# A change to a kernel

A Trainium2 kernel in raw Bass. Each change is traced through the code before it is run; then its result is given, and at the end why.

## The inputs

From the reference program:

~~~python
D_MODEL = 1024
BATCH = 1
SEQ = 2048
DEPTH = 1
DEC_BATCH = 8
DEC_SEQ = 8
PAST_LEN = 16384
PAGE_SIZE = 128
N_MEM = 256
MIX_WIDTH = 2 * D_MODEL
ML_WIDTH = D_MODEL
ML_HEADS = 4
ML_HEAD_DIM = ML_WIDTH // ML_HEADS
CONV_CH = D_MODEL // 2
CONV_K = 3
XA_WIDTH = D_MODEL // 2
XA_HEADS = 4
XA_HEAD_DIM = XA_WIDTH // XA_HEADS
CHUNK = 64
EPS = 1e-6
IN_SIZES = [ML_WIDTH] * 5 + [ML_HEADS, ML_HEADS] + [CONV_CH] * 4 + [XA_WIDTH] * 2
IN_COLS = sum(IN_SIZES)
kernel_name = "hybrid_mlstm_shortconv_memxattn_step"
_drawn_inputs = setup_inputs
def setup_inputs(seed: int = 0) -> dict:
    key = jax.random.key(seed)
    ks = jax.random.split(key, 20)
    nrm = jax.random.normal
    f32 = jnp.float32
    x_prompt = nrm(ks[0], (BATCH, SEQ, D_MODEL), f32)
    x_sample = nrm(ks[1], (DEC_BATCH, DEC_SEQ, D_MODEL), f32)
    state_mlstm_C = 0.05 * nrm(ks[2], (DEPTH, DEC_BATCH, ML_HEADS, ML_HEAD_DIM, ML_HEAD_DIM), f32)
    state_mlstm_n = 0.5 * nrm(ks[3], (DEPTH, DEC_BATCH, ML_HEADS, ML_HEAD_DIM), f32)
    state_mlstm_m = jax.random.uniform(ks[4], (DEPTH, DEC_BATCH, ML_HEADS), f32, 0.0, 4.0)
    state_conv = 0.5 * nrm(ks[5], (DEPTH, DEC_BATCH, CONV_K - 1, CONV_CH), f32)
    cache_mem_k = nrm(ks[6], (DEPTH, DEC_BATCH, N_MEM, XA_HEADS, XA_HEAD_DIM), f32)
    cache_mem_v = nrm(ks[7], (DEPTH, DEC_BATCH, N_MEM, XA_HEADS, XA_HEAD_DIM), f32)
    mem_prompt = nrm(ks[8], (BATCH, N_MEM, D_MODEL), f32)
    g_norm = 1.0 + 0.05 * nrm(ks[9], (DEPTH, D_MODEL), f32)
    w_in = nrm(ks[10], (DEPTH, D_MODEL, IN_COLS), f32) * D_MODEL ** -0.5
    forget_bias = jnp.tile(jnp.linspace(3.0, 6.0, ML_HEADS, dtype=f32), (DEPTH, 1))
    b_if = jnp.concatenate([0.1 * nrm(ks[11], (DEPTH, ML_HEADS), f32),
                            forget_bias + 0.1 * nrm(ks[12], (DEPTH, ML_HEADS), f32)], axis=-1)
    g_head = 1.0 + 0.05 * nrm(ks[13], (DEPTH, ML_WIDTH), f32)
    conv_w = nrm(ks[14], (DEPTH, CONV_K, CONV_CH), f32) * CONV_K ** -0.5
    conv_b = 0.02 * nrm(ks[15], (DEPTH, CONV_CH), f32)
    g_mem = 1.0 + 0.05 * nrm(ks[16], (DEPTH, D_MODEL), f32)
    w_mem_kv = nrm(ks[17], (DEPTH, D_MODEL, 2 * XA_WIDTH), f32) * D_MODEL ** -0.5
    w_out = nrm(ks[18], (DEPTH, MIX_WIDTH, D_MODEL), f32) * MIX_WIDTH ** -0.5
    g_final = 1.0 + 0.05 * nrm(ks[19], (D_MODEL,), f32)
    return {"x_prompt": x_prompt, "x_sample": x_sample,
            "state_mlstm_C": state_mlstm_C, "state_mlstm_n": state_mlstm_n,
            "state_mlstm_m": state_mlstm_m, "state_conv": state_conv,
            "cache_mem_k": cache_mem_k, "cache_mem_v": cache_mem_v,
            "mem_prompt": mem_prompt,
            "g_norm": g_norm, "w_in": w_in, "b_if": b_if, "g_head": g_head,
            "conv_w": conv_w, "conv_b": conv_b, "g_mem": g_mem, "w_mem_kv": w_mem_kv,
            "w_out": w_out, "g_final": g_final}
def setup_inputs(seed=0):
    import zlib
    import numpy as np
    out = dict(_drawn_inputs(seed))
    spreads = {}
    factors = {'g_head': 2.912, 'conv_b': 8.0, 'cache_mem_k': 3.737, 'cache_mem_v': 2.917}
    for name, (base, spread) in spreads.items():
        noise = np.random.default_rng([zlib.crc32(name.encode()), seed]).standard_normal(out[name].shape)
        drawn = base * np.exp(spread * noise) if base else spread * noise
        out[name] = __import__('jax').numpy.asarray(drawn.astype(out[name].dtype))
    for name, factor in factors.items():
        out[name] = (out[name] * factor).astype(out[name].dtype)
    return out
~~~

## The kernel

This version passes the check below. Parts that the changes do not touch are left out, as marked.

~~~python
from contextlib import ExitStack
import concourse.bass as bass
from concourse import mybir
F32 = mybir.dt.float32
F32R = mybir.dt.float32r
ALU = mybir.AluOpType
ACT = mybir.ActivationFunctionType
AX = mybir.AxisListType
P = 128
D = 1024
KD = D // P
T = 2048
DB, DT = 8, 8
TS = DB * DT
TT = T + TS
NT = T // P
H = 4
HD = 256
# ... lines 19 to 27 left out
KM = 8
SQ = 32
# ... lines 30 to 37 left out
def wait(eng, sem, value):
    if isinstance(value, int) and value <= 0:
        return
    eng.wait_ge(sem, value)
def layer(nc, x_prompt, x_sample, st_C, st_n, st_m, st_conv, mem_k, mem_v, mem_prompt,
          g_norm, w_in, b_if, g_head, conv_w, conv_b, g_mem, w_mem_kv, w_out, g_final,
# ... lines 44 to 46 left out
    with ctx:
        S, X, M = (Semaphores(nc, stage) for stage in ("proj", "attend", "recur"))
        ctx.enter_context(nc.allow_non_contiguous_dma(reason="small states and gates change their layout"))
        def dram(name, shape):
            return nc.dram_tensor(name, shape, F32, kind="Internal").ap()
        def sb(c, name, shape, dt=F32, side="left"):
            return c.enter_context(nc.sbuf_tensor(name, shape, dt, side=side))
        w = dict(
            qk=dram("scr_qk", (16, P, TT)), xa=dram("scr_xa", (8, P, TT)), vo=dram("scr_vo", (16, P, TS)), vob=dram("scr_vob", (3, T // SQ, SQ, SQ, SQ)), z=dram("scr_z", (8, P, TT)),
# ... lines 56 to 62 stand in the diff
        ident = sb(ctx, "ident", [P, P])
        columns = gate_columns(lambda *a: sb(ctx, *a))
        def overlay(at, name, shape, dt=F32):
# ... lines 66 to 70 left out
        raw = sb(ctx, "raw", [P, KD, 512])
        work = sb(ctx, "work", [P, 2112])
        xf = overlay(0, "xf", [P, 7, 4, HALF])
        wide = overlay(0, "m_wide", [P, 8 * D])
        syhl = overlay(4 * D, "m_s_y", [P, 8, 2, TS], F32R)
        convw = sb(ctx, "convw", [P, 2, 4, D], F32R)
        yh, yl = (overlay(137216 + 4 * D * i, name, [P, KM, P], F32R) for i, name in enumerate(("out_yh", "out_yl")))
        block = ctx.enter_context(nc.Block())
        with ExitStack() as c01:
            wstage = sb(c01, "wstage", [P, D])
            spare = sb(c01, "spare", [P, 640])
            xh = sb(c01, "xh", [P, 7, 4, HALF], F32R)
            with ExitStack() as c:
                sb(c, "xl_front", [P, 28 * HALF - (SLOTS + 2) * D])
                rows = sb(c, "rows", [P, SLOTS, D])
# ... lines 86 to 92 stand in the diff
        nT = sb(ctx, "nT", [P, 2, DB * H])
        mask, smask = sb(ctx, "mask", [P, P]), sb(ctx, "smask", [P, 4 * DT])
        sb(ctx, "shift", [P, 24])
# ... lines 96 to 99 left out
        attend(nc, block, S, X, overlay, bank, w, ident, raw, work, convw, area, nT, mask, smask, kv, late_w, res, yh, yl, wmh, wml,
               work[:, 2104:2112], mem_k, mem_v, mv_prompt, w_out, x_prompt, x_sample, st_n)
        recur(nc, block, X, M, overlay, bank, w, ident, raw, last_y, work, wide, syhl, area, nT, mask, smask, columns, late_w, res, yh, yl,
# ... lines 103 to 112 left out
def row_bcast(v, n):
    return v.partition_broadcast(n)
HALF = 352
PASS = 2 * HALF
PASSES = TT // PASS
ROW_TILES = [[(PASS * s + max(0, P * i - 64 * (s == 1)), 64 if i == (5, 0, 5)[s] else P) for i in range(6)]
# ... lines 119 to 121 left out
HOME = {(0, 0): A11, (0, 1): A12, (1, 0): S3, (1, 1): A22}
def pieces(s, tile):
    a, n = ROW_TILES[s][tile]
    at = a - PASS * s
    out = []
    for half in range(2):
        lo, hi = max(at, HALF * half), min(at + n, HALF * (half + 1))
        if lo < hi:
            out.append((half, lo - HALF * half, hi - lo, lo - at))
    return out
def x_rows(x_prompt, x_sample, s, tile):
    a, n = ROW_TILES[s][tile]
    return x_prompt[0, a:a + n, :] if a < T else x_sample.rearrange("b t d -> (b t) d")
NR = 8
SLOTS = 7
# ... lines 137 to 139 left out
         ("v", 2), ("z", 1), ("v", 3), ("z", 2), ("o", 0), ("z", 3), ("o", 1), ("zx", 0), ("o", 2), ("zx", 1),
         ("o", 3), ("qx", 0), ("qx", 1)]
PAIRS = [job for job in ORDER if job[0] != "gate"]
# ... lines 143 to 149 stand in the diff
def pair_weights(w_in, kind, i):
    rows = w_in[0].rearrange("(k p) n -> p k n", p=P)
    if kind in ("u", "cv"):
        first, second = {"u": (1, 2), "cv": (0, 3)}[kind]
        return [(slice(P * j, P * (j + 1)), rows[:, :, COL_CV + a * CC + P * i:COL_CV + a * CC + P * (i + 1)])
                for j, a in enumerate((first, second))]
    at = FIRST_COLUMN[kind] + 2 * P * i
    return [(slice(0, 2 * P), rows[:, :, at:at + 2 * P])]
# ... lines 158 to 165 left out
class Counts:
    def __init__(self):
        blocks = pairs = convs = 0
        last = [0] * 7
        loads, stores = [0, 0], [[0, 0], [0, 0]]
        posts = [0, 0]
        self.block, self.pair, self.free, self.loaded, self.stored, self.posted, self.convs = [], [], [], [], [], [], []
# ... lines 173 to 204 left out
    if kind == "qk":
        return 1 if i < 4 else 5
    return (4 + (s == PASSES - 1)) if kind in ("v", "o") else 1
# ... lines 208 to 214 stand in the diff
    gcol = gmem[:, 0:KD]
    wraw = raw_pairs(raw)
    wt = sb("wt", [P, 3, 4, P])
    wh, wl = sb("wh", [P, 7, 4, P], F32R), sb("wl", [P, 7, 4, P], F32R)
    snap = sb("snap", [P, 4, HALF])
# ... lines 220 to 225 stand in the diff
    kvs = work[:, 0:2048].rearrange("p (i n) -> p i n", i=4)
    mkT = xin[:, :].rearrange("p (h s) -> p h s", h=H)
    ss1, sd1, rs1 = (sb(n, [P, NR]) for n in ("ss1", "sd1", "rs1"))
    eps = sb("eps", [P, 1])
    ss = sb("ss2", [P, 6, 2])
    ms = sb("ms2", [P, 6])
    rs = sb("rs2", [P, 6])
    mhalf = sb("mhalf", [P, 1])
    gall = sb("gall", [P, 15, 8])
    graw, gd = gall[:, 0:KD], gall[:, KD:12]
# ... lines 236 to 239 left out
    cst = small[:, 24:88].rearrange("p (b w j) -> p b w j", b=DB, w=2)
    keep = sb("keep", [P, 4, 2])
    cnew = sb("cnew", [P, 1 + DB, 2, 4])
    us = sb("us", [P, DB, 10])
    bif = sb("bif", [P, 1])
    R96 = H * NT + H * DB
    gi, gf, gF, gt, gz, gw = (sb(n, [R96, P]) for n in ("gi", "gf", "gF", "gt", "gz", "gw"))
    gi2, gf2 = gF, gw
    gm = sb("gm1", [R96, 1])
    fl, gl, mn, mprev = (sb(n, [H, NT]) for n in ("fl", "gl", "mn", "mprev"))
    ut = work[:, 0:PASS + 2]
    yc = work[:, PASS + 2:2 * PASS + 2]
    th = (work[:, 0:PASS], work[:, PASS + 2:2 * PASS + 2])
    thc = sb("thc", [P, PASS])
    crow = thc[0:72, 0:P]
    srow = gt[0:88, :]
    gst = work[:, 0:HALF]
    N = len(JOBS)
    G = 2 * UNITS_A_PASS + 1
    CN = COUNTS
    LAST_U = JOBS.index((PASSES - 1, "u", 3))
    mkT0, q0, yc0 = (work[:, a:b].rearrange("p (h t) -> p h t", h=4) for a, b in WORK_PARTS)
    pr0 = wstage[:, :].rearrange("p (h t) -> p h t", h=H)
    mx0, nb0, sums0, rsum0 = (work[:, 2048 + H * i:2048 + H * (i + 1)] for i in range(4))
# ... lines 264 to 267 left out
    def backs(u, kh):
        src = bank[2 * (u % 2) + kh].ap().rearrange("p (k n) -> p k n", k=4)
# ... lines 270 to 287 left out
    def turned_tile(q, after):
        s, at = q // UNITS_A_PASS, place(q) - after
        return at // EVERY if s < PASSES - 1 and at >= 0 and at % EVERY == 0 and at // EVERY < 6 else None
    def dest(q, n):
        s, kind, i = JOBS[q]
        c = slice(PASS * s, PASS * (s + 1))
        to, at = {"qk": (w["qk"], 2 * i), "z": (w["z"], 2 * i),
                  "qx": (w["xa"], 2 * i), "zx": (w["xa"], 4 + 2 * i), "cv": (w["yc"], i)}[kind]
        return to[at + n, :, c]
    def store_squares(sp, q, n, sem):
        s, kind, i = JOBS[q]
        f, made = 2 * (i % 4) + n, stage[:, CN.pair[q] % 2, n, :]
        groups = (min(T, PASS * (s + 1)) - PASS * s) // SQ
        to = w["vob"][("v", "o", "qk").index(kind), PASS // SQ * s:PASS // SQ * s + groups]
        for b in range(4):
            sp.dma_start(to[:, :, 4 * f + b, :].rearrange("g i j -> i g j"),
                         made[SQ * b:SQ * (b + 1), 0:SQ * groups].rearrange("p (g j) -> p g j", j=SQ)).then_inc(sem, 16)
        if s == PASSES - 1 and kind != "qk":
            sp.dma_start(w["vo"][8 * (kind == "o") + f], made[:, SQ * groups:PASS]).then_inc(sem, 16)
    def outputs(q):
        p = CN.pair[q] % 2
        return [[stage[:, p, n, HALF * half:HALF * (half + 1)] for half in range(2)] for n in range(2)]
    def before_write(eng, q, n):
        r = CN.pair[q]
# ... lines 312 to 319 stand in the diff
            wait(sp, S["x_turned"], u - SLOTS + 1)
            wait(sp, S["rows_squared"], u - SLOTS + 1)
            src = mem_prompt[0, u * P:(u + 1) * P, :] if u < 2 else x_rows(x_prompt, x_sample, 0, u - 2)
            sp.dma_start(rows[:row_count(u), u % SLOTS, :], src).then_inc(S[f"rows_loaded{u % SLOTS}"], 16)
# ... lines 324 to 330 left out
        sp.dma_start(gx[:, :], row_bcast(g_norm[0], P)).then_inc(S["gain_loaded"], 16)
# ... lines 332 to 343 left out
        for half in range(2):
            sp.dma_start(bif[64 * half:64 * half + 8, :], b_if[0].rearrange("(a b) -> a b", b=1)).then_inc(S["bif_loaded"], 16)
# ... lines 346 to 380 left out
                    store_squares(sp, q, n, S[f"stored{p}{n}"])
        def load_x(q):
            i = turned_tile(q, LOADS)
# ... lines 384 to 393 stand in the diff
                r = H * NT + h * DB
                yield tile[r:r + DB, 0:DT], d[h, T:TT].rearrange("(b t) -> b t", t=DT)
        gate_stores = [0]
        def gate_chain(q):
            at = q - G
            if at == 3:
                sp.wait_ge(S["gate_out"], 64 * PASSES)
                sp.wait_ge(S["gate_set"], 5)
                for tile, row in ((gi, 0), (gf, H), (gi2, 8), (gf2, 8 + H)):
                    for part, d in by_head(w["gate"][row:row + H], tile):
                        sp.dma_start(part, d).then_inc(S["gate_loaded"], 16)
                for h in range(H):
                    r = H * NT + h * DB
                    sp.dma_start(gm[r:r + DB, :], st_m[0, :, h:h + 1]).then_inc(S["gate_loaded"], 16)
            if at == 11:
                sp.wait_ge(S["gate_scanned"], 1)
                sp.dma_start(w["last"][0:1, :].rearrange("a r -> r a"), gF[0:H * NT, P - 1:P]).then_inc(S["last_stored"], 16)
                sp.dma_start(w["last"][1:2, :].rearrange("a r -> r a"), gt[0:H * NT, P - 1:P]).then_inc(S["last_stored"], 16)
            if at == 12:
                sp.wait_ge(S["last_stored"], 32)
                sp.dma_start(fl[:, :], w["last"][0].rearrange("(h c) -> h c", h=H)).then_inc(S["last_loaded"], 16)
                sp.dma_start(gl[:, :], w["last"][1].rearrange("(h c) -> h c", h=H)).then_inc(S["last_loaded"], 16)
            if at == 15:
                sp.wait_ge(S["m_ready"], 1)
                sp.dma_start(m_prompt.rearrange("a b h -> h (a b)"), mn[:, NT - 1:NT]).then_inc(S["gate_stored"], 16)
                sp.dma_start(w["mprev"].rearrange("(h c) -> h c", h=H), mprev[:, :]).then_inc(S["mprev_stored"], 16)
# ... lines 420 to 425 left out
            if at in tables:
# ... lines 427 to 431 left out
                if name == "negr":
                    for h in range(H):
                        r = H * NT + h * DB
                        sp.dma_start(m_sample[0, :, h:h + 1], gF[r:r + DB, DT - 1:DT]).then_inc(S["gate_stored"], 16)
                        gate_stores[0] += 1
                if name == "a":
                    sp.dma_start(w["wc"].rearrange("(r a) -> r a", a=1), gf[:, P - 1:P]).then_inc(S["wc_stored"], 16)
            if at == 23:
                sp.wait_ge(S["wc_stored"], 16)
                sp.dma_start(columns["wcb"][:, :], row_bcast(w["wc"][0:H * NT], P)).then_inc(S["decay_loaded"], 16)
# ... lines 442 to 446 left out
        def conv_weight(q):
            k = (q - G - 1) // 6
            if q > G and (q - G) % 6 == 1 and k < 4:
                wait(sp, S["wc_low"], k)
                sp.dma_start(wstage[:, :], w_out[0, (KM + k) * P:(KM + k + 1) * P, :]).then_inc(S["wstage_loaded"], 16)
        def next_stage(q):
            if q == N - 2:
                sp.wait_ge(S["post"], CN.posts)
                sources = (w["mkT"], w["xa"][0:H, :, 0:P].rearrange("f p t -> p f t"), w["yc"][:, :, 0:P].rearrange("f p t -> p f t"))
                for (a, b), src in zip(WORK_PARTS, sources):
                    sp.dma_start(work[:, a:b].rearrange("p (h t) -> p h t", h=4), src).then_inc(X["first_inputs"], 16)
            if q >= N - 2:
                p = CN.pair[q] % 2
                sp.wait_ge(S["w_low"], CN.block[q] + 7)
# ... lines 461 to 466 stand in the diff
        sp.dma_start(srow[24:88, :], st_conv[0].rearrange("b w (j p) -> (b w j) p", p=P)).then_inc(S["small_loaded"], 16)
        for q in range(N):
# ... lines 469 to 474 stand in the diff
            conv_states(q)
            conv_weight(q)
# ... lines 477 to 485 left out
    @block.gpsimd
    def _(pool):
        pool.memset(eps[:, :], EPS).then_inc(S["eps_ready"], 1)
        pool.memset(ident[:, :], 0.0).then_inc(S["ident_zero"], 1)
# ... lines 490 to 519 left out
        def rstd(q):
# ... lines 521 to 523 left out
            s = q // UNITS_A_PASS
            pool.wait_ge(S["x_squared"], 2 * (6 * s + i) + 2)
# ... lines 526 to 533 left out
            sync(pool.tensor_scalar(ms[:, c], ms[:, c], 1.0 / D, EPS, ALU.mult, ALU.add))
            pool.tensor_tensor(rs[:, c], ms[:, c], mhalf[:, :], ALU.pow).then_inc(S["x_rstd"], 1)
        def sums(q):
# ... lines 537 to 546 stand in the diff
                             (S4, A12, S2, ALU.subtract))[at]
            pool.tensor_tensor(xf[:, out], xf[:, a], xf[:, b], op).then_inc(S["s_made"], 1)
        combine(0)
# ... lines 550 to 556 left out
    @block.tensor
    def _(pe):
        def product(q, b, out, first):
            pe.wait_ge(S["w_low"], CN.block[q] + b + 1)
            if place(q) == 0:
                pe.wait_ge(S["x_low"], 7 * (q // UNITS_A_PASS) + b + 1)
            for k in range(4):
                pe.matmul(out, wh[:, b, k, :], xh[:, b, k, :], start=(first and k == 0), stop=False, skip_group_check=True)
                pe.matmul(out, wh[:, b, k, :], xl[:, b, k, :], start=False, stop=False, skip_group_check=True)
                m = pe.matmul(out, wl[:, b, k, :], xh[:, b, k, :], start=False, stop=(k == 3), skip_group_check=True)
# ... lines 567 to 591 stand in the diff
            pe.wait_ge(S["gate_ws_scaled"], 1)
            pe.wait_ge(S["gate_em"], 1)
            pe.wait_ge(S["gate_scanned"], 1)
            pe.wait_ge(S["gate_evacuated"], PASSES)
            for n, tile in enumerate((gi, gw, gt)):
                m = pe.transpose(bank[6][:, n * R96:(n + 1) * R96], tile[:, :], ident[:R96, :R96])
            for j in range(4):
                for n, tile in enumerate((gi, gw, gt)):
                    m = pe.matmul(bank[7][32 * j:32 * j + DT, 8 * n:8 * n + 8], tile[:, 0:DT],
                                  ident[:R96, H * NT:R96].rearrange("p (h i j) -> p j i h", h=H, i=2)[:, j], start=True,
                                  stop=True, skip_group_check=True)
            m.then_inc(S["columns_turned"], 1)
        def turn_small(q):
# ... lines 605 to 608 left out
            pe.transpose(bank[7][:, 0:88], srow, ident[:88, :88]).then_inc(S["small_turned"], 1)
        def turn_states(q):
# ... lines 611 to 614 left out
            pe.transpose(bank[7][0:72, 0:P], cnew.ap().rearrange("p s w j -> p (s w j)"), ident[:, :]).then_inc(S["states_turned"], 1)
# ... lines 616 to 618 left out
        done = [0]
        def key_values(steps):
            for m in range(done[0], done[0] + steps):
                k, st = m // 2, m % 2
                pe.wait_ge(S[f"wkv_loaded{k % 3}"], 16 * (k // 3 + 1))
                for kv in range(2):
                    last = pe.matmul(bank[4 + 2 * st + kv][:, :], memT[:, k, st * P:(st + 1) * P],
# ... lines 626 to 648 left out
        def first_scores():
# ... lines 650 to 652 left out
            for h in range(H):
                m = pe.matmul(bank[h // 2][:, (h % 2) * NM:(h % 2 + 1) * NM], q0[:, h, :], mkT0[:, h, :], start=True, stop=True)
                if h % 2:
                    m.then_inc(X["scores_summed"], 1)
# ... lines 657 to 662 left out
        for q in range(N):
# ... lines 664 to 681 left out
                first_scores()
            pe.wait_ge(S["snap"], 4 * r + 3)
            product(q, 4, b, False)
# ... lines 685 to 691 stand in the diff
    @block.scalar
    def _(act):
        def w_high(q, b):
# ... lines 695 to 701 left out
            act.activation(halves(q, b)[0], source(q, b), ACT.Copy).then_inc(S["w_high"], 1)
        def x_high(q, b):
            if first_of_pass(q):
# ... lines 705 to 707 left out
                act.wait_ge(S["product"], CN.block[q - 1] + b + 1)
                act.activation(xh[:, b], xf[:, b], ACT.Copy).then_inc(S["x_high"], 1)
        def evacuate(q, i):
# ... lines 711 to 714 left out
            if i in (0, 1, 2, 4):
                n = min(i, 3)
                act.wait_ge(S["product"], CN.block[q] + i + 1)
# ... lines 718 to 756 left out
        def gate_chain(q):
# ... lines 758 to 768 left out
            if at == 24:
                act.wait_ge(S["columns_turned"], 1)
                for n, name in enumerate(("gc", "wsc", "emc")):
                    act.activation(columns[name][:, :, :], bank[6][:, n * R96:n * R96 + H * NT].rearrange("p (h c) -> p h c", h=H),
                                   ACT.Copy).then_inc(S["columns_made"], 1)
                act.wait_ge(S["gate_set"], 7)
                for j in range(4):
                    rows = slice(32 * j, 32 * j + DT)
                    act.activation(columns["sg"][rows], bank[7][rows, 0:24].rearrange("p (n i h) -> p n i h", n=3, i=2),
                                   ACT.Copy).then_inc(S["columns_made"], 1)
        def small_back(q):
            if q == 3:
                act.wait_ge(S["small_turned"], 1)
                act.activation(small[:, :], bank[7][:, 0:88], ACT.Copy).then_inc(S["small_ready"], 1)
                act.activation(work[:, 2104:2112], bank[7][:, 0:8], ACT.Copy).then_inc(S["small_ready"], 1)
            if q == G + 19:
                act.wait_ge(S["states_turned"], 1)
                act.activation(crow, bank[7][0:72, 0:P], ACT.Copy).then_inc(S["crow_ready"], 1)
        def conv_weight(q):
            at = q - G - 4
            if at >= 0 and at % 6 == 0 and at // 6 < 4:
                k = at // 6
                act.wait_ge(S["wstage_loaded"], 16 * (k + 1))
                act.activation(wch[:, k, :], wstage[:, :], ACT.Copy).then_inc(S["wc_high"], 1)
        def squares(q):
            i = turned_tile(q, SQUARES)
            if i is None:
                return
            s = q // UNITS_A_PASS
            n = ROW_TILES[s + 1][i][1]
# ... lines 799 to 821 stand in the diff
            wait(act, S["rows_squared"], u)
            act.activation(junk[:n, :], rows[:n, u % SLOTS, :], ACT.Square, accum_out=ss1[:n, c]).then_inc(S["rows_squared"], 1)
            act.wait_ge(S["rows_squared"], u + 1)
            act.activation(sd1[:n, c], ss1[:n, c], ACT.Sqrt, scale=1.0 / D, bias=eps[:n, :]).then_inc(S["std_ready"], 1)
        def rows_back(u):
            act.wait_ge(S["x_turned"], u + 1)
            for dst, src in backs(u, 0):
                act.activation(dst, src, ACT.Copy).then_inc(S["back0"], 1)
        def first_high(b):
            if b in (S1, S2, S3, S4):
                act.wait_ge(S["s_ready"], {S1: 1, S2: 2, S3: 3, S4: 4}[b])
            else:
                act.wait_ge(S["back0"], moved(NR - 1))
                act.wait_ge(S["back1"], moved(NR - 1))
            act.activation(xh[:, b], xf[:, b], ACT.Copy).then_inc(S["x_high"], 1)
        act.dma_start(gcol, g_mem[0].rearrange("(k p) -> p k", p=P)).then_inc(S["gm_loaded"], 16)
        act.wait_ge(S["eps_ready"], 1)
        act.activation(sd1[:, 0:1], eps[:, :], ACT.Sqrt).then_inc(S["sqrt_table"], 1)
# ... lines 840 to 852 left out
        def memory_out(q, i):
# ... lines 854 to 868 left out
            if q == 1 and i == 0:
                for st in range(2):
                    act.wait_ge(S["key_turned"], st + 1)
                    act.activation(mkT[:, :, st * P:(st + 1) * P], bank[4 + st].ap().rearrange("p (h s) -> p h s", h=H),
                                   ACT.Copy).then_inc(S["mkT_ready"], 1)
                act.wait_ge(S["mkT_ready"], 2)
                act.dma_start(w["mkT"], mkT).then_inc(S["kv_stored"], 16)
        def next_stage(q, i):
            if q != N - 1:
                return
            if i == 1:
                act.wait_ge(X["first_inputs"], 48)
                act.activation(yh[:, 0:4, :], yc0, ACT.Copy).then_inc(X["cv_high"], 1)
            if i == 4:
                act.wait_ge(X["nb_ready"], 1)
                act.wait_ge(S["wc_low"], 4)
                for g in range(4):
                    act.activation(pr0[:, g, :], bank[g // 2][:, (g % 2) * NM:(g % 2 + 1) * NM], ACT.Exp,
                                   bias=nb0[:, g:g + 1], scale=XA_SCALE, accum_out=sums0[:, g:g + 1]).then_inc(X["exp_ready"], 1)
        for q in range(N):
            for i in range(7):
# ... lines 890 to 893 left out
                w_high(*next_block(q, i))
                x_high(q + 1, i)
# ... lines 896 to 902 stand in the diff
            gate_chain(q)
        for i in range(3):
            post(N - 1, i)
        act.wait_ge(S["columns_made"], 7)
    @block.vector
    def _(dve):
# ... lines 909 to 911 left out
        def w_low(q, b):
            if not 0 <= b < blocks(q):
                return
            dve.wait_ge(S["w_high"], CN.block[q] + b + 1)
            high, _, low = halves(q, b)
            dve.tensor_tensor(low, source(q, b), high.bitcast(F32), ALU.subtract).then_inc(S["w_low"], 1)
        def x_low(q, b):
            if first_of_pass(q):
                s = q // UNITS_A_PASS
                dve.wait_ge(S["x_high"], 7 * s + b + 1)
                dve.tensor_tensor(xl[:, b], xf[:, b], xh[:, b].bitcast(F32), ALU.subtract).then_inc(S["x_low"], 1)
        def evacuate(q, i):
# ... lines 924 to 928 left out
            out, src, add, n = {3: (c11, h, 0, 0), 5: (c12, g, 2, 1), 6: (c21, h, 3, 0)}[i]
            dve.wait_ge(S["product"], CN.block[q] + i + 1)
# ... lines 931 to 1024 left out
        def gate_chain(q, i):
# ... lines 1026 to 1030 left out
            if (at, i) == (6, 2):
                ch.sync()
                dve.scalar_tensor_tensor(gt[:, :], gf[:, :], -1.0, gf[:, :], ALU.mult, ALU.max).then_inc(S["gate_abs"], 1)
# ... lines 1034 to 1044 left out
            if (at, i) == (10, 4):
                ch.sync()
                dve.tensor_tensor_scan(gt[:, :], gi[:, :], gz[:, :], -3.0e38, ALU.max, ALU.add).then_inc(S["gate_scanned"], 1)
            if (at, i) == (14, 1):
                dve.wait_ge(S["last_loaded"], 32)
                ch.step(dve.tensor_tensor_scan(mn[:, :], gl[:, :], fl[:, :], 0.0, ALU.max, ALU.add))
                ch.step(dve.memset(mprev[:, :], 0.0))
            if (at, i) == (14, 2):
                ch.sync()
                dve.tensor_copy(mprev[:, 1:NT], mn[:, 0:NT - 1]).then_inc(S["m_ready"], 1)
            if (at, i) == (18, 1):
                dve.wait_ge(S["m_loaded"], 16)
                ch.step(dve.tensor_scalar(gt[:, :], gt[:, :], gm[:, 0:1], None, ALU.max))
            if (at, i) == (18, 2):
                ch.sync()
                dve.tensor_scalar(gz[:, :], gt[:, :], -1.0, None, ALU.mult).then_inc(S["gate_r"], 1)
                dve.tensor_tensor(gF[:, :], gF[:, :], gt[:, :], ALU.add).then_inc(S["gate_r"], 1)
# ... lines 1062 to 1088 stand in the diff
        dve.memset(columns["sg"][:, 2:3], 1.0).then_inc(S["gate_set"], 1)
        def norm_rows(u):
            n, c = row_count(u), slice(u, u + 1)
            dve.wait_ge(S["std_ready"], u + 1)
            dve.reciprocal(rs1[:n, c], sd1[:n, c]).then_inc(S["rstd_ready"], 1)
# ... lines 1094 to 1096 left out
            if u == 2:
                dve.wait_ge(S["gain_loaded"], 16)
            dve.scalar_tensor_tensor(rows[:n, u % SLOTS, :], rows[:n, u % SLOTS, :], rs1[:n, c], gx[:n, :],
                                     ALU.mult, ALU.mult).then_inc(S["rows_normed"], 1)
        def memory_back(u):
            dve.wait_ge(S["x_turned"], u + 1)
            dve.wait_ge(S["gm_loaded"], 16)
            for kh in range(2):
                (dst, src), = backs(u, kh)
                dve.tensor_tensor(dst, src, gcol[:, 4 * kh:4 * kh + 4].unsqueeze(2).broadcast_to([P, 4, P]),
                                  ALU.mult).then_inc(S[f"back{kh}"], 1)
        def rows_back(u):
            dve.wait_ge(S["x_turned"], u + 1)
            for dst, src in backs(u, 1):
                dve.tensor_copy(dst, src).then_inc(S["back1"], 1)
        def first_low(b):
            dve.wait_ge(S["x_high"], b + 1)
            dve.tensor_tensor(xl[:, b], xf[:, b], xh[:, b].bitcast(F32), ALU.subtract).then_inc(S["x_low"], 1)
# ... lines 1115 to 1150 left out
        def next_stage(q, i):
            if q != N - 1:
                return
            if i == 2:
                dve.wait_ge(X["cv_high"], 1)
                dve.tensor_tensor(yl[:, 0:4, :], yc0, yh[:, 0:4, :].bitcast(F32), ALU.subtract).then_inc(X["cv_split"], 1)
            if i == 3:
                for n in range(2):
                    dve.wait_ge(X["scores_summed"], n + 1)
# ... lines 1160 to 1162 left out
                dve.tensor_scalar(nb0[:, :], mx0[:, :], -XA_SCALE, None, ALU.mult).then_inc(X["nb_ready"], 1)
            if i == 5:
                dve.wait_ge(X["exp_ready"], 4)
                ch.step(dve.reciprocal(rsum0[:, :], sums0[:, :]))
                ch.sync()
                for g in range(4):
                    dve.tensor_scalar(pr0[:, g, :], pr0[:, g, :], rsum0[:, g:g + 1], None, ALU.mult).then_inc(X["p_ready"], 1)
        for q in range(N):
            for i in range(7):
                evacuate(q, i)
                next_stage(q, i)
                post(q - 1, i)
                gate_chain(q, i)
# ... lines 1176 to 1184 stand in the diff
            post(N - 1, i)
TILES = NT + 1
SAMPLE_JOBS = {7: 0, 11: 1}
# ... lines 1188 to 1203 left out
def attend(nc, block, before, S, overlay, bank, w, ident, raw, work, convw, area, nT, mask, smask, kv, late_w, res, yh, yl, wmh, wml, gh,
# ... lines 1205 to 1235 left out
    at = {job: n for n, job in enumerate(jobs)}
# ... lines 1237 to 1242 left out
    x_rows = x_prompt[0]
# ... lines 1244 to 1252 left out
    def _(sp):
# ... lines 1254 to 1265 left out
        def load_x(t):
            if t < TILES:
                wait(sp, S[f"acc_stored{t % 2}"], 16 * (t // 2))
                src = tile_rows(x_rows, t) if t < NT else x_smp
# ... lines 1270 to 1528 left out
    def _(dve):
# ... lines 1530 to 1550 left out
        def xa_low(t):
            dve.wait_ge(S["xa_high"], t + 1)
            src = xst[:, :, :] if t < NT else sy[:, :, :]
# ... lines 1554 to 1639 left out
def recur(nc, block, before, S, overlay, bank, w, ident, raw, last_y, work, wide, syhl, area, nT, mask, smask, columns, late_w, res, yh, yl,
# ... lines 1641 to 1666 left out
    so, gf = overlay(8224, "m_s_o", [P, 2, HD]), overlay(10272, "m_gf", [P, D])
    acc = (overlay(46080, "m_acc0", [P, D]), overlay(50176, "m_acc1", [P, D]), overlay(14368, "m_acc2", [P, D]))
    few = overlay(32768, "m_few", [P, 64])
    half, den, rden, ssq, msq, rinv, coef = (few[:, H * i:H * (i + 1)] for i in range(7))
# ... lines 1671 to 1688 left out
        return sum(back_of(x) is not None for x in range(t))
# ... lines 1690 to 2117 left out
    def _(act):
# ... lines 2119 to 2225 left out
        def last_square(n):
            act.wait_ge(S["res_added"], 2 * (NT - 1) + n + 1)
            to = (oss[:, NT - 1:NT], osl[:, 2:3])[n]
# ... lines 2229 to 2231 left out
        for n in range(2):
            act.wait_ge(S["s_folded"], n + 1)
            to = (oss[0:TS, NT:TILES], osl[0:TS, 0:1])[n]
# ... lines 2235 to 2276 left out
        def add(s, halves=(0, 1)):
# ... lines 2278 to 2502 left out
~~~

## The check

Each version is built for the chip and then run in the instruction-level simulator with its race detector on. The run must end, and the outputs must be finite and agree with the reference within bounds. A version can fail by a data race, a semaphore race, a deadlock, NaN or inf, wrong values, a read of memory that it has not written, or a refusal by the build. The simulator fills memory that was never written with NaN and refuses most reads of bytes that still belong to an earlier tile.

## Change 1, to the kernel above

~~~diff
--- before.py
+++ after.py
@@ -56,7 +56,7 @@
             yc=dram("scr_yc", (4, P, TT)), acc=dram("scr_acc", (TT + TS, D)),
             gate=dram("scr_gate", (16, TT)), negr=dram("scr_negr", (H, TT)),
             a=dram("scr_a", (H, TT)), g=dram("scr_g", (H, TT)), ws=dram("scr_ws", (H, TT)),
-            em=dram("scr_em", (H, TT)), last=dram("scr_last", (2, H * NT)), mprev=dram("scr_mprev", (H * NT,)),
+            em=dram("scr_em", (H, TT)), last=dram("scr_last", (2, H * NT)), mprev=dram("scr_mprev", (H * NT,)), rate=dram("scr_rate", (2 * 6, P)),
             mkT=dram("scr_mkT", (P, H, NM)),
             wc=dram("scr_wc", (H * NT + H * DB,)))
         bank = [ctx.enter_context(nc.psum_tensor(f"bank{i}", [P, 512], F32)) for i in range(8)]
@@ -86,7 +86,7 @@
                 gm, junk = sb(c, "gm", [P, D]), sb(c, "junk", [P, D])
             xl = sb(c01, "xl", [P, 7, 4, HALF], F32R)
             with ExitStack() as c:
-                project(nc, block, S, X, lambda *a: sb(c, *a), bank, ident, w, xf, convw, wstage, xh, xl, rows, gm, junk, raw, work, yh, yl,
+                project(nc, block, S, X, lambda *a: sb(c, *a), bank, ident, w, xf, convw, wstage, spare, xh, xl, rows, gm, junk, raw, work, yh, yl,
                         columns, x_prompt, x_sample, g_norm, mem_prompt, g_mem, w_mem_kv, mk_prompt, mv_prompt, w_in, w_out, b_if,
                         g_head, conv_w, conv_b, st_conv, st_m, conv_prompt, conv_sample, m_prompt, m_sample)
         area = sb(ctx, "area", [P, AREA])
@@ -143,7 +143,7 @@
 UNITS_A_PASS = len(ORDER)
 JOBS = [(s, kind, i) for s in range(PASSES) for kind, i in ORDER]
 FIRST_COLUMN = {"qk": COL_QK, "v": COL_TM, "o": COL_TM + D, "z": COL_TM + 2 * D, "qx": COL_XA, "zx": COL_XA + 512}
-LOADS, SQUARES, NORMS, BACKS, SUMS = 3, 4, 5, 6, 27
+LOADS, SQUARES, RATES, SPREADS, TURNS, SCALES, SUMS = 3, 4, 5, 6, 6, 7, 28
 EVERY = 4
 def raw_pairs(raw):
     return raw.ap().rearrange("p k n -> p (k n)").rearrange("p (r k n) -> p r k n", r=2, k=KD)
@@ -208,7 +208,7 @@
 def stored_rows(kind):
     return {"u": (), "cv": (0,), "gate": ()}.get(kind, (0, 1))
 COUNTS = Counts()
-def project(nc, block, S, X, sb, bank, ident, w, xf, convw, wstage, xh, xl, rows, gmem, junk, raw, work, yh, yl, columns, x_prompt, x_sample,
+def project(nc, block, S, X, sb, bank, ident, w, xf, convw, wstage, spare, xh, xl, rows, gmem, junk, raw, work, yh, yl, columns, x_prompt, x_sample,
             g_norm, mem_prompt, g_mem, w_mem_kv, mk_prompt, mv_prompt, w_in, w_out, b_if,
             g_head, conv_w, conv_b, st_conv, st_m, conv_prompt, conv_sample, m_prompt, m_sample):
     wch, wcl = convw[:, 0], convw[:, 1]
@@ -220,6 +220,7 @@
     stage = sb("stage", [P, 2, 2, PASS])
     xin = sb("xin2", [P, D])
     gx = sb("gx2", [P, D])
+    rate, gxc = spare[:, 0:P], spare[:, P:P + KD]
     wkv = (*(stage[:, 0].rearrange("p a n -> p (a n)")[:, 0:D], stage[:, 1].rearrange("p a n -> p (a n)")[:, 0:D]),
            snap.ap().rearrange("p a n -> p (a n)")[:, 0:D])
     memT = work[:, 0:KD * NM].rearrange("p (k s) -> p k s", k=KD)
@@ -312,8 +313,10 @@
         p = r % 2
         wait(eng, S[f"stored{p}{n}"], CN.stored[q][n])
         wait(eng, S["post"], CN.posted[q - 1][0] if q else 0)
-    def turned_before(s, i):
-        return sum(len(pieces(x + 1, j)) for x in range(s + 1) for j in range(6) if (x, j) < (s, i))
+    def x_squares(n):
+        return gx[:, 0:KD * n].rearrange("p (k t) -> p k t", k=KD)
+    def tile_pieces(s, i):
+        return sum(len(pieces(x + 1, j)) for x in range(s + 1) for j in range(6) if (x, j) <= (s, i))
     @block.sync
     def _(sp):
         def load_rows(u):
@@ -384,10 +387,29 @@
             if i is not None:
                 s = q // UNITS_A_PASS + 1
                 a, n = ROW_TILES[s][i]
-                wait(sp, S["x_turned2"], 6 * (s - 1) + i)
+                wait(sp, S["x_squared"], 2 * (6 * (s - 1) + i))
                 if s == 1 and i == 0:
                     sp.wait_ge(S["kv_stored"], 80)
-                sp.dma_start(xin[:n, :], x_rows(x_prompt, x_sample, s, i)).then_inc(S["x_loaded"], 16)
+                    sp.wait_ge(S["rows_normed"], NR - 2)
+                rows = x_rows(x_prompt, x_sample, s, i)
+                sp.dma_start(xin[:n, :], rows).then_inc(S["x_loaded"], 16)
+                wait(sp, S["x_turned2"], 2 * (tile_pieces(s - 1, i) - len(pieces(s, i))))
+                for f in range(4):
+                    sp.dma_start(x_squares(n)[SQ * f:SQ * (f + 1)].rearrange("p k (g c) -> p k g c", c=SQ),
+                                 rows.rearrange("(g r) (k f c) -> f r k g c", r=SQ, f=4, c=SQ)[f]).then_inc(S["x_squares_loaded"], 16)
+        def spread_rate(q):
+            i = turned_tile(q, RATES)
+            if i is not None:
+                s = q // UNITS_A_PASS
+                n = ROW_TILES[s + 1][i][1]
+                sp.wait_ge(S["x_rstd"], 6 * s + i + 1)
+                sp.dma_start(w["rate"][6 * s + i:6 * s + i + 1, 0:n].rearrange("a t -> t a"), rs[:n, i:i + 1]).then_inc(S["rate_stored"], 16)
+            i = turned_tile(q, SPREADS)
+            if i is not None:
+                s = q // UNITS_A_PASS
+                sp.wait_ge(S["rate_stored"], 16 * (6 * s + i + 1))
+                wait(sp, S["x_back"], KD * (tile_pieces(s, i) - len(pieces(s + 1, i))))
+                sp.dma_start(rate, row_bcast(w["rate"][6 * s + i], P)).then_inc(S["rate_loaded"], 16)
         def by_head(d, tile):
             for h in range(H):
                 yield tile[h * NT:(h + 1) * NT, :], d[h, 0:T].rearrange("(c t) -> c t", t=P)
@@ -461,6 +483,7 @@
                 for k in (2 * p, 2 * p + 1):
                     sp.dma_start(late_weights(raw)[:, k, :], w_out[0, (12 + k) * P:(13 + k) * P, :]).then_inc(X[f"wx_loaded{p}"], 16)
         load(2)
+        sp.dma_start(gxc, g_norm[0].rearrange("(k p) -> p k", p=P)).then_inc(S["gain_turned"], 16)
         sp.dma_start(srow[0:8, :], g_head[0].rearrange("(f p) -> f p", p=P)).then_inc(S["small_loaded"], 16)
         sp.dma_start(srow[8:20, :], conv_w[0].rearrange("a (j p) -> (a j) p", p=P)).then_inc(S["small_loaded"], 16)
         sp.dma_start(srow[20:24, :], conv_b[0].rearrange("(j p) -> j p", p=P)).then_inc(S["small_loaded"], 16)
@@ -469,6 +492,7 @@
             if q + 2 < N and q:
                 load(q + 2)
             load_x(q)
+            spread_rate(q)
             next_stage(q)
             store(q - 1)
             gate_chain(q)
@@ -537,10 +561,8 @@
             s, at = q // UNITS_A_PASS, place(q) - SUMS
             if s >= PASSES - 1 or not 0 <= at < 4:
                 return
-            done = sum(len(pieces(x + 1, i)) for x in range(s + 1) for i in range(6))
             if at == 0:
-                pool.wait_ge(S["x_back0"], done)
-                pool.wait_ge(S["x_back1"], done)
+                pool.wait_ge(S["x_back"], KD * tile_pieces(s, 5))
             else:
                 pool.wait_ge(S["s_made"], 4 * s + at)
             out, a, b, op = ((S1, S3, A22, ALU.add), (S2, S1, A11, ALU.subtract), (S3, A11, S3, ALU.subtract),
@@ -567,25 +589,15 @@
             m.then_inc(S["product"], 1)
         def gates(q):
             s = q // UNITS_A_PASS
-            wait(pe, S["x_back0"], sum(len(pieces(x, i)) for x in range(1, s + 1) for i in range(6)))
-            wait(pe, S["x_back1"], sum(len(pieces(x, i)) for x in range(1, s + 1) for i in range(6)))
-            if s == 0:
+            if s:
+                pe.wait_ge(S["x_back"], KD * tile_pieces(s - 1, 5))
+            else:
                 pe.wait_ge(S["gd_ready"], 1)
             for k in range(4):
                 for j, (at, x) in enumerate(((0, A11), (4, A12), (0, S1), (KD, A22))):
                     m = pe.matmul(bank[6][32 * j:32 * j + 32, 0:HALF], gate_weights[:, 8 * (at + k):8 * (at + k) + 32],
                                   xf[:, x, k, :], start=(k == 0), stop=(k == 3), skip_group_check=True)
             m.then_inc(S["gates_summed"], 1)
-        def turn(q):
-            i = turned_tile(q, NORMS)
-            if i is None:
-                return
-            s = q // UNITS_A_PASS
-            n = ROW_TILES[s + 1][i][1]
-            pe.wait_ge(S["x_normed"], 6 * s + i + 1)
-            for k in range(KD):
-                m = pe.transpose(bank[6 + k // 4][:, (k % 4) * P:(k % 4) * P + n], xin[:n, k * P:(k + 1) * P], ident[:n, :n])
-            m.then_inc(S["x_turned2"], 1)
         def turn_columns(q):
             if q != G + 22:
                 return
@@ -685,7 +697,6 @@
             product(q, 5, g, False)
             pe.wait_ge(S["out_dve"], 3 * r + 1)
             product(q, 6, h, True)
-            turn(q)
             turn_small(q)
             turn_states(q)
             turn_columns(q)
@@ -799,23 +810,9 @@
             act.wait_ge(S["pool_set"], 2)
             act.wait_ge(S["x_loaded"], 16 * (6 * s + i + 1))
             wait(act, S["x_rstd"], 6 * s + i)
-            done = turned_before(s, i)
-            wait(act, S["x_back0"], done)
-            wait(act, S["x_back1"], done)
             for half in range(2):
                 act.activation(bank[6 + half][:n, :], xin[:n, 512 * half:512 * (half + 1)], ACT.Square,
                                accum_out=ss[:n, i, half:half + 1]).then_inc(S["x_squared"], 1)
-        def back(q):
-            i = turned_tile(q, BACKS)
-            if i is None:
-                return
-            s = q // UNITS_A_PASS
-            act.wait_ge(S["x_turned2"], 6 * s + i + 1)
-            wait(act, S["x_high"], 7 * (s + 1) if s else 0)
-            wait(act, S["x_low"], 7 * (s + 1))
-            src = bank[6].ap().rearrange("p (k n) -> p k n", k=4)
-            for half, to, n, at in pieces(s + 1, i):
-                act.activation(xf[:, HOME[half, 0], :, to:to + n], src[:, :, at:at + n], ACT.Copy).then_inc(S["x_back0"], 1)
         def square_rows(u):
             n, c = row_count(u), slice(u, u + 1)
             act.wait_ge(S[f"rows_loaded{u % SLOTS}"], 16 * (u // SLOTS + 1))
@@ -896,7 +893,6 @@
                 if i == 3:
                     small_back(q)
                     squares(q)
-                    back(q)
                 if i == 5:
                     conv_weight(q)
             gates_back(q)
@@ -1062,27 +1058,32 @@
             if (at, i) == (20, 1):
                 dve.wait_ge(S["gate_ws"], 1)
                 dve.tensor_scalar(gw[:, :], gw[:, :], K_SCALE, None, ALU.mult).then_inc(S["gate_ws_scaled"], 1)
-        def norm(q):
-            i = turned_tile(q, NORMS)
+        def turn_squares(q):
+            i = turned_tile(q, TURNS)
             if i is None:
                 return
             s = q // UNITS_A_PASS
-            n = ROW_TILES[s + 1][i][1]
+            xsq = x_squares(ROW_TILES[s + 1][i][1])
+            dve.wait_ge(S["x_squares_loaded"], 64 * (6 * s + i + 1))
+            wait(dve, S["x_high"], 7 * (s + 1) if s else 0)
+            dve.wait_ge(S["gates_summed"], s + 1)
+            for half, to, n, at in pieces(s + 1, i):
+                for kh in range(2):
+                    dve.transpose(xf[:, HOME[half, kh], :, to:to + n], xsq[:, 4 * kh:4 * kh + 4, at:at + n]).then_inc(S["x_turned2"], 1)
+        def scale_rows(q, kh):
+            i = turned_tile(q, SCALES)
+            if i is None:
+                return
+            s = q // UNITS_A_PASS
             if s == i == 0:
-                dve.wait_ge(S["gain_loaded"], 16)
-            dve.wait_ge(S["x_rstd"], 6 * s + i + 1)
-            dve.scalar_tensor_tensor(xin[:n, :], xin[:n, :], rs[:n, i:i + 1], gx[:n, :], ALU.mult,
-                                     ALU.mult).then_inc(S["x_normed"], 1)
-        def back(q):
-            i = turned_tile(q, BACKS)
-            if i is None:
-                return
-            s = q // UNITS_A_PASS
-            dve.wait_ge(S["x_turned2"], 6 * s + i + 1)
-            dve.wait_ge(S["gates_summed"], s + 1)
-            src = bank[7].ap().rearrange("p (k n) -> p k n", k=4)
+                dve.wait_ge(S["gain_turned"], 16)
+            dve.wait_ge(S["rate_loaded"], 16 * (6 * s + i + 1))
+            dve.wait_ge(S["x_turned2"], 2 * tile_pieces(s, i))
             for half, to, n, at in pieces(s + 1, i):
-                dve.tensor_copy(xf[:, HOME[half, 1], :, to:to + n], src[:, :, at:at + n]).then_inc(S["x_back1"], 1)
+                for k in range(4):
+                    x = xf[:, HOME[half, kh], k, to:to + n]
+                    dve.scalar_tensor_tensor(x, x, gxc[:, 4 * kh + k:4 * kh + k + 1], rate[:, at:at + n], ALU.mult,
+                                             ALU.mult).then_inc(S["x_back"], 1)
         for tile, value in ((gi, MASKED), (gf, 0.0), (gz, 0.0), (gi2, 0.0), (gf2, 0.0)):
             dve.memset(tile[:, :], value).then_inc(S["gate_set"], 1)
         dve.memset(columns["sg"][:, 0:2], 0.0).then_inc(S["gate_set"], 1)
@@ -1176,9 +1177,9 @@
                 if i == 0:
                     conv_weight(q)
                 if i == 3:
-                    back(q)
-                if i == 4:
-                    norm(q)
+                    turn_squares(q)
+                if i in (4, 5):
+                    scale_rows(q, i - 4)
                 w_low(*next_block(q, i))
                 x_low(q + 1, i)
         for i in range(7):
~~~

### Trace

1. Hunks in order.
- `rate=dram("scr_rate", (2 * 6, P))`: new DRAM scratch, 12 rows of 128.
- `project(... spare ...)`: `spare` [P, 640] becomes visible. `rate` takes columns 0:128 and `gxc` columns 128:136.
- Places become RATES 5, SPREADS 6, TURNS 6, SCALES 7, SUMS 28.
- `x_squares(n)` views `gx`. `tile_pieces` is an inclusive piece count.
- `load_x`: new waits, plus four DMAs into `gx` (`x_squares_loaded`, 64 a tile).
- `spread_rate`: `rs` column to `w["rate"]` row, then the row broadcast to `rate`.
- `gxc` load (`gain_turned`).
- Pool `sums` and PE `gates` wait on `x_back`. PE `turn` is removed.
- ACT `squares` loses its `x_back0`/`x_back1` waits. ACT `back` is removed.
- DVE `norm` and `back` become `turn_squares` and `scale_rows`, called at i = 3 and i = 4, 5.

2. Is the block layout right? The load puts x[32g+r, 128k+32f+c] at partition 32f+r, block k, column 32g+c. VectorE transposes 32x32 blocks, so column 32g+r of partition 32f+c gets token 32g+r, feature 128k+32f+c. That equals the layout `xf` had. It needs 32-aligned pieces. With HALF = 352 = 11·32, pass 1 tiles start at 0 (64 rows), 64, 192, 320, and the tile at 320 is cut 32 + 96. In pass 2 the tile at 256 is cut 96 + 32. Every cut is a multiple of 32.

3. Does `gx` fit, and is its gain dead? `gx[:, 0:KD*n]` is 1024 columns at n = 128, and `gx` is [P, D]. The gain's readers are the six row tiles u = 2..7; `sp.wait_ge(S["rows_normed"], NR - 2)` asks for 6, so all are done. Later refills wait `2 * (tile_pieces(s - 1, i) - len(pieces(s, i)))`, which is two transposes for every earlier piece. The first value is 0 and is skipped.

4. Is `xin` overwritten too early? Its only remaining tile reader is the ACT Square pair. `wait(sp, S["x_squared"], 2 * (6 * (s - 1) + i))` covers all earlier pairs, and `kv_stored` 80 stands before the first tile. No reader is left out.

5. Can `xf` be overwritten while read? Readers are ACT `x_high`, DVE `x_low`, PE `gates` and Pool's combinations. `turn_squares` waits `x_high` (for s = 0, DVE's own `first_low` already waited each value) and `gates_summed` s+1. The combinations precede the high parts that read them, through the `s_ready` waits shown for the first pass; the later form lies in omitted lines. `x_low` comes from DVE itself, and the `gates_summed` wait covers it, since PE waited for `x_low` in the products of place 0, before the gates.

6. PSUM banks 6 and 7 after the removed waits. The removed `x_back` waits protected transposes that no longer exist. Gate sums in bank 6 come at place 1 (G = 2·UNITS_A_PASS + 1), while squares start at place 4. For the next pass, PE waits `x_back`, whose chain is DVE from `rate_loaded`, from SP, from `x_rstd`, from Pool, from `x_squared`. PE therefore follows ACT's writes. `small_back` at q = 3 precedes the first squares at q = 4 on ACT.

7. Counts. `x_back` gains 4 for each piece and kh, so KD = 8 a piece. `gates` and `sums` both wait KD·tile_pieces(·, 5), which is the pass total. The spread's wait, KD·(tile_pieces − own), is all earlier tiles. `x_turned2` gains 2 a piece, and `scale_rows` waits 2·tile_pieces(s, i). The numbers agree.

8. Can it deadlock? Tile i: load at place 3+4i, squares at 4+4i, rate store at 5+4i, spread and turn at 6+4i, scale at 7+4i. SP's load waits on a turn at place 2+4i, one job back. Its rate wait depends on ACT's squares one job back. The last scale is at 27, before SUMS at 28. The parts of `rstd` that choose its place are left out. No printed wait points forward.

9. Can `rs` be rewritten under the rate store? Pass s+1's Pool write follows `x_squared` of a tile that SP loads only after waiting `rate_stored` for the same column in the earlier pass. Ordered.

10. What bytes does the broadcast read? The store is `w["rate"][6*s+i:6*s+i+1, 0:n]` from `rs[:n, i:i+1]`. The load is `sp.dma_start(rate, row_bcast(w["rate"][6 * s + i], P))`, the full row of P = 128. For the first tile, s = 0 and i = 0, `ROW_TILES[1][0]` has n = 64 (from `64 if i == (5, 0, 5)[s]`). Row 0 then has elements 0..63 written and 64..127 never written by anyone. Does another row's store cover them? Each store targets its own row 6s+i, and no printed line clears `scr_rate`. The same happens at s = 1, i = 5, row 11.

11. Are those values used? `rate[:, at:at+n]` stays below 64 for that tile, so no wrong product reaches `xf`. The read itself still happens: the DMA takes 64 unwritten words for every one of 128 partitions. A simulator that fills unwritten memory with NaN, under a check that forbids reading unwritten memory, has this on every schedule. The other round trips shown are whole: `last` is stored over all H·NT entries before it is read.

12. Operand legality. `gxc` and the xf operands start at partition 0, and both tensor inputs are in SBUF in one quadrant. The transposes are SBUF to SBUF with both dims multiples of 32; the Trainium skill gives a 32x32 form but times only bf16. The `x_squares` source has four dims (r, k, g, c) with a contiguous 32-element run; the Trainium skill does not give a dim limit for a plain DMA. A build refusal stays possible but is not shown by any line.

13. Weighing. Synchronisation and layout hold. The one concrete fault is the full-row read of a half-written DRAM row at the first short tile, certain on every schedule. The forecast is a stop on a read of unwritten memory, with a build refusal over the new DMA or transpose shapes as the lesser risk, and a pass if a DMA's unused NaN words are tolerated.

Verdict before the run: it reads memory that it has not written, or goes out of bounds (chance of passing: 27 in 100).

### Result

The version failed with a data race.

~~~text
RaceCondition: Single-core race (core 0)
WRITE(spare) without proper synchronization with prior op READ(xf) which is DVE instruction #35, but this WRITE is only synchronized with DVE instructions through #32. The current op is SDMA packets on HWDGE queue of SP (qSPDynamicHW) engines 0,1,2,3,4,5,6,7,8,9,10,11,12,13,14,15 (#22 on engine 0).
Prior Instruction I-15984 : DVE TensorTensor wait:S[back1_proj]>=9 out=[dt.float32@xf_set+1408:[[9856, 128], [1, 1408]]] in=[dt.float32@xf_set+5632:[[9856, 128], [1, 1408]], dt.float32@xf_set+8448:[[9856, 128], [1, 1408]]] op=AluOpType.add  update:S[s_ready_proj]++1
Current Instruction I-82 :  SP DMACopy out=[dt.float32@spare_set+128:[[640, 128], [1, 8], [1, 1]]] in=[dt.float32@in_g_norm_set:[[1, 128], [128, 8], [1, 1]]] queue=qSPDynamicHW mode=Copy oob_is_err=True cce_op=AluOpType.bypass single_packet=False ant_dge_precooked=True  update:S[gain_turned_proj]+=16
~~~

## Trying a fix

The message sets SP's `gxc` load, writing `spare` columns 128:136, against DVE #35 reading `xf` elements 5632:7040 and 8448:9856 for `s_ready`. One SBUF range has two names. `xf` has 7·4·352 = 9856 words; `convw`, `wstage` and `spare` total 8192 + 1024 + 640 = 9856. Likely, since `overlay` is left out, `xf` starts at `convw`: then `spare` is its last 640 words, and `spare` 128 is `xf` 9344, inside the second read. The change's `rate, gxc = spare[...]` line set this off; waiting cannot cure it, because both must live beside `xf`. `rate` hits it too. Printed passes use `work` only to 2·PASS + 2 = 1410, memory to 2048 before `kv_stored` 80, and the next stage from N-2. Both names therefore move there, and the gain load moves behind that wait. Step 10's half-written `scr_rate` row also needs a read of only n words.

~~~diff
--- before.py
+++ after.py
@@ -87,5 +87,5 @@
             xl = sb(c01, "xl", [P, 7, 4, HALF], F32R)
             with ExitStack() as c:
-                project(nc, block, S, X, lambda *a: sb(c, *a), bank, ident, w, xf, convw, wstage, spare, xh, xl, rows, gm, junk, raw, work, yh, yl,
+                project(nc, block, S, X, lambda *a: sb(c, *a), bank, ident, w, xf, convw, wstage, xh, xl, rows, gm, junk, raw, work, yh, yl,
                         columns, x_prompt, x_sample, g_norm, mem_prompt, g_mem, w_mem_kv, mk_prompt, mv_prompt, w_in, w_out, b_if,
                         g_head, conv_w, conv_b, st_conv, st_m, conv_prompt, conv_sample, m_prompt, m_sample)
@@ -209,5 +209,5 @@
     return {"u": (), "cv": (0,), "gate": ()}.get(kind, (0, 1))
 COUNTS = Counts()
-def project(nc, block, S, X, sb, bank, ident, w, xf, convw, wstage, spare, xh, xl, rows, gmem, junk, raw, work, yh, yl, columns, x_prompt, x_sample,
+def project(nc, block, S, X, sb, bank, ident, w, xf, convw, wstage, xh, xl, rows, gmem, junk, raw, work, yh, yl, columns, x_prompt, x_sample,
             g_norm, mem_prompt, g_mem, w_mem_kv, mk_prompt, mv_prompt, w_in, w_out, b_if,
             g_head, conv_w, conv_b, st_conv, st_m, conv_prompt, conv_sample, m_prompt, m_sample):
@@ -221,5 +221,5 @@
     xin = sb("xin2", [P, D])
     gx = sb("gx2", [P, D])
-    rate, gxc = spare[:, 0:P], spare[:, P:P + KD]
+    rate, gxc = work[:, 1920:1920 + P], work[:, 1920 - KD:1920]
     wkv = (*(stage[:, 0].rearrange("p a n -> p (a n)")[:, 0:D], stage[:, 1].rearrange("p a n -> p (a n)")[:, 0:D]),
            snap.ap().rearrange("p a n -> p (a n)")[:, 0:D])
@@ -392,4 +392,5 @@
                     sp.wait_ge(S["kv_stored"], 80)
                     sp.wait_ge(S["rows_normed"], NR - 2)
+                    sp.dma_start(gxc, g_norm[0].rearrange("(k p) -> p k", p=P)).then_inc(S["gain_turned"], 16)
                 rows = x_rows(x_prompt, x_sample, s, i)
                 sp.dma_start(xin[:n, :], rows).then_inc(S["x_loaded"], 16)
@@ -410,5 +411,6 @@
                 sp.wait_ge(S["rate_stored"], 16 * (6 * s + i + 1))
                 wait(sp, S["x_back"], KD * (tile_pieces(s, i) - len(pieces(s + 1, i))))
-                sp.dma_start(rate, row_bcast(w["rate"][6 * s + i], P)).then_inc(S["rate_loaded"], 16)
+                n = ROW_TILES[s + 1][i][1]
+                sp.dma_start(rate[:, 0:n], row_bcast(w["rate"][6 * s + i, 0:n], P)).then_inc(S["rate_loaded"], 16)
         def by_head(d, tile):
             for h in range(H):
@@ -484,5 +486,4 @@
                     sp.dma_start(late_weights(raw)[:, k, :], w_out[0, (12 + k) * P:(13 + k) * P, :]).then_inc(X[f"wx_loaded{p}"], 16)
         load(2)
-        sp.dma_start(gxc, g_norm[0].rearrange("(k p) -> p k", p=P)).then_inc(S["gain_turned"], 16)
         sp.dma_start(srow[0:8, :], g_head[0].rearrange("(f p) -> f p", p=P)).then_inc(S["small_loaded"], 16)
         sp.dma_start(srow[8:20, :], conv_w[0].rearrange("a (j p) -> (a j) p", p=P)).then_inc(S["small_loaded"], 16)
~~~

The gain and the rates leave the bytes of `xf`, and their first writes follow the memory stage's stores. The half row is no longer read past n. No SBUF is added and no count changes. The main risk is a left-out user of `work` between columns 1912 and 2048 during the passes; others are the three-dimensional transposes and the left-out waits of `x_high`. A pass is somewhat likelier than not. Chance of passing: 58 in 100.

The patched version passed the check.

The race report is gone and no fault follows, so the cure holds in the simulator; the patched version was not run on a chip. It cures the fault rather than quieting it, and gives up only the early gain load. "Printed passes use `work` only to 2·PASS + 2 = 1410" is false: `small_back` writes `work[:, 2104:2112]` at q = 3, clear of 1912:2048. That left-out lines spare those columns was a guess. The n-word read was not tested alone.

## Why change 1 failed

The rule, from the code and the message: bytes that carry two names need an order between any two accesses of which one writes, whichever name each uses, and the two values need separate homes while both live. Before the change no printed line read or wrote `spare`, so nothing met `xf` there. The message itself reports that the two names meet; the exact offset of `spare` inside `xf` rests on the left-out lines of `overlay` and on the sizes. The blamed write is new; the blamed read, a DVE combination, is in no line of the diff.

A second fault stood in step 10, though no run stopped on it: a DMA may read only the words of a `scr_rate` row that its store wrote.

A chip would be harmed: the Trainium skill's overview says engines synchronise only through semaphores, and gain words in block 6, or x over `gxc`, corrupt values.

The trace in hindsight. Step 1 recorded "`rate` takes columns 0:128 and `gxc` columns 128:136" of `spare`, and no later step asked whose bytes those are. The sizes printed beside `overlay(0, "xf", ...)` raised the question of why a 640-word filler exists.

Step 5 listed readers of `xf` without adding writes through `spare`. Its list was also short: it gave the combinations to Pool alone, while the message shows that a DVE TensorTensor does at least one of them in the first pass. Step 13's "Synchronisation and layout hold" was therefore false for synchronisation. Step 12 cleared `gxc` on start partition and quadrant only.

Step 10's finding follows from the code, but the failing run stopped earlier, so it was never seen in a message. The patched version reads only n words. Step 13 ranked it first, although the `gxc` load is issued before the loop over q and so before any rate broadcast.

To carry over. When a change starts using a previously idle tile in a kernel with overlays, add up the neighbouring tiles against each overlay's size, and treat every access to the tile, where the bytes overlap, as an access to that overlay.
